# A change to a kernel

A Trainium2 kernel in Tile for eight cores. Each change is traced through the code before it is run; then its result is given, and at the end why.

## The reference

~~~python
import jax, jax.numpy as jnp
from jax import lax
import numpy as np
D_MODEL = 2048
BATCH = 1
SEQ = 512
DEPTH = 1
CTX_LEN = 256
GRID_W = 64
D_MIX = D_MODEL
GLA_HEADS = 4
GLA_DK = 128
GLA_DV = 256
GLA_KW = GLA_HEADS * GLA_DK
GLA_VW = GLA_HEADS * GLA_DV
GATE_RANK = 16
GATE_NORM = 16.0
CHUNK = 64
CONV_W = D_MIX - GLA_VW
CONV_K = 3
FFN_HIDDEN = -(-8 * D_MODEL // (3 * 256)) * 256
IN_COLS = 2 * GLA_KW + 2 * GLA_VW + 2 * GATE_RANK + 3 * CONV_W
EPS = 1e-6
kernel_name = "hymba_style_gla_shortconv_flow_block"
def rmsnorm(x, g):
    x32 = x.astype(jnp.float32)
    y = x32 * lax.rsqrt(jnp.mean(x32 * x32, axis=-1, keepdims=True) + EPS)
    return y.astype(x.dtype) * g
def modulate(h, shift, scale):
    return h * (1.0 + scale) + shift
def split_proj(p):
    sizes = [GLA_KW, GLA_KW, GLA_VW, GLA_VW, GATE_RANK, GATE_RANK, CONV_W, CONV_W, CONV_W]
    idx = np.cumsum(sizes)[:-1].tolist()
    return jnp.split(p, idx, axis=-1)
def gla_chunked(q, k, v, log_a, s0):
    b_, n, h, _ = q.shape
    dv = v.shape[-1]
    nc = n // CHUNK
    def blk(t):
        return t.reshape(b_, nc, CHUNK, h, t.shape[-1]).transpose(0, 3, 1, 2, 4)
    q, k, v, log_a = blk(q), blk(k), blk(v), blk(log_a)
    cum = jnp.cumsum(log_a, axis=3)
    last = cum[:, :, :, -1:, :]
    q_e = q * jnp.exp(cum)
    k_e = k * jnp.exp(-cum)
    tri = jnp.tril(jnp.ones((CHUNK, CHUNK), dtype=bool))
    scores = jnp.where(tri, jnp.einsum('bhnid,bhnjd->bhnij', q_e, k_e), 0.0)
    o_intra = jnp.einsum('bhnij,bhnjv->bhniv', scores, v)
    ds = jnp.einsum('bhnjd,bhnjv->bhndv', k * jnp.exp(last - cum), v)
    decay = jnp.exp(last[:, :, :, 0, :])
    def step(s, inp):
        d, u = inp
        return d[..., None] * s + u, s
    s_final, s_prev = lax.scan(step, s0, (jnp.moveaxis(decay, 2, 0), jnp.moveaxis(ds, 2, 0)))
    s_prev = jnp.moveaxis(s_prev, 0, 2)
    o = o_intra + jnp.einsum('bhnid,bhndv->bhniv', q_e, s_prev)
    return o.transpose(0, 2, 3, 1, 4).reshape(b_, n, h, dv), s_final
def gla_bidir(q, k, v, la_f, la_b, s0_f, s0_b):
    o_f, s_f = gla_chunked(q, k, v, la_f, s0_f)
    flip = lambda t: jnp.flip(t, axis=1)
    o_b, s_b = gla_chunked(flip(q), flip(k), flip(v), flip(la_b), s0_b)
    return o_f + flip(o_b), s_f, s_b
def gla_inputs(q, k, v, lf, lb, w_gf, b_gf, w_gb, b_gb):
    b_, n = q.shape[:2]
    heads = lambda t, d: t.reshape(b_, n, GLA_HEADS, d).astype(jnp.float32)
    qh = heads(q, GLA_DK) * (GLA_DK ** -0.5)
    kh = heads(k, GLA_DK)
    vh = heads(v, GLA_DV)
    la_f = heads(jax.nn.log_sigmoid((lf @ w_gf + b_gf).astype(jnp.float32)) / GATE_NORM, GLA_DK)
    la_b = heads(jax.nn.log_sigmoid((lb @ w_gb + b_gb).astype(jnp.float32)) / GATE_NORM, GLA_DK)
    return qh, kh, vh, la_f, la_b
def conv_grid(u, w):
    b_, n, ch = u.shape
    rows = n // GRID_W
    gp = jnp.pad(u.reshape(b_, rows, GRID_W, ch), ((0, 0), (0, 0), (CONV_K // 2, CONV_K // 2), (0, 0)))
    y = sum(w[j] * gp[:, :, j:j + GRID_W] for j in range(CONV_K))
    return y.reshape(b_, n, ch)
def conv_seq(u, w):
    n = u.shape[1]
    up = jnp.pad(u, ((0, 0), (CONV_K // 2, CONV_K // 2), (0, 0)))
    return sum(w[j] * up[:, j:j + n] for j in range(CONV_K))
def mix_output(o_gla, g, cb, cc, cx, conv_fn, conv_w, gla_g, w_out):
    b_, n = g.shape[:2]
    o32 = o_gla * lax.rsqrt(jnp.mean(o_gla * o_gla, axis=-1, keepdims=True) + EPS)
    o = (o32.astype(g.dtype) * gla_g).reshape(b_, n, GLA_VW) * jax.nn.silu(g)
    y_conv = cb * conv_fn(cc * cx, conv_w)
    return jnp.concatenate([o, y_conv], axis=-1) @ w_out
def swiglu(h, wg, wu, wd):
    return (jax.nn.silu(h @ wg) * (h @ wu)) @ wd
def setup_float32(seed: int = 0) -> dict:
    key = jax.random.key(0)
    ks = jax.random.split(key, 24)
    nrm = lambda k, shape, s: jax.random.normal(k, shape, jnp.float32) * s
    D, L = D_MODEL, DEPTH
    return {
        "x": nrm(ks[0], (BATCH, SEQ, D), 1.0),
        "c": nrm(ks[1], (BATCH, D), 1.0),
        "ctx": nrm(ks[2], (BATCH, CTX_LEN, D), 1.0),
        "c_ctx": nrm(ks[3], (D,), 1.0),
        "w_mod": nrm(ks[4], (L, D, 6 * D), 0.5 * D ** -0.5),
        "b_mod": nrm(ks[5], (L, 6 * D), 0.01),
        "norm1_g": 1.0 + nrm(ks[6], (L, D), 0.05),
        "norm2_g": 1.0 + nrm(ks[7], (L, D), 0.05),
        "w_in": nrm(ks[8], (L, D, IN_COLS), D ** -0.5),
        "w_gate_f": nrm(ks[9], (L, GATE_RANK, GLA_KW), GATE_RANK ** -0.5),
        "b_gate_f": nrm(ks[10], (L, GLA_KW), 0.1),
        "w_gate_b": nrm(ks[11], (L, GATE_RANK, GLA_KW), GATE_RANK ** -0.5),
        "b_gate_b": nrm(ks[12], (L, GLA_KW), 0.1),
        "gla_norm_g": 1.0 + nrm(ks[13], (L, GLA_DV), 0.05),
        "conv_w": nrm(ks[14], (L, CONV_K, CONV_W), CONV_K ** -0.5),
        "w_out": nrm(ks[15], (L, D_MIX, D), D_MIX ** -0.5),
        "w_ffn_gate": nrm(ks[16], (L, D, FFN_HIDDEN), D ** -0.5),
        "w_ffn_up": nrm(ks[17], (L, D, FFN_HIDDEN), D ** -0.5),
        "w_ffn_down": nrm(ks[18], (L, FFN_HIDDEN, D), FFN_HIDDEN ** -0.5),
        "final_g": 1.0 + nrm(ks[19], (D,), 0.05),
    }
def reference_float32(x, c, ctx, c_ctx, w_mod, b_mod, norm1_g, norm2_g, w_in, w_gate_f, b_gate_f,
              w_gate_b, b_gate_b, gla_norm_g, conv_w, w_out, w_ffn_gate, w_ffn_up, w_ffn_down,
              final_g):
    b_ = x.shape[0]
    for i in range(DEPTH):
        mx = jax.nn.silu(c) @ w_mod[i] + b_mod[i]
        mc = jax.nn.silu(c_ctx) @ w_mod[i] + b_mod[i]
        sh1, sc1, gt1, sh2, sc2, gt2 = [t[:, None, :] for t in jnp.split(mx, 6, axis=-1)]
        sh1c, sc1c, gt1c, sh2c, sc2c, gt2c = jnp.split(mc, 6, axis=-1)
        hc = modulate(rmsnorm(ctx, norm1_g[i]), sh1c, sc1c)
        qc, kc, vc, gc, lfc, lbc, cbc, ccc, cxc = split_proj(hc @ w_in[i])
        qh, kh, vh, la_f, la_b = gla_inputs(qc, kc, vc, lfc, lbc, w_gate_f[i], b_gate_f[i],
                                             w_gate_b[i], b_gate_b[i])
        s0 = jnp.zeros((b_, GLA_HEADS, GLA_DK, GLA_DV), jnp.float32)
        o_c, s_f, s_b = gla_bidir(qh, kh, vh, la_f, la_b, s0, s0)
        hx = modulate(rmsnorm(x, norm1_g[i]), sh1, sc1)
        q, k, v, g, lf, lb, cb, cc, cx = split_proj(hx @ w_in[i])
        qh, kh, vh, la_f, la_b = gla_inputs(q, k, v, lf, lb, w_gate_f[i], b_gate_f[i],
                                             w_gate_b[i], b_gate_b[i])
        o_x, _, _ = gla_bidir(qh, kh, vh, la_f, la_b, s_f, s_b)
        mix = mix_output(o_x, g, cb, cc, cx, conv_grid, conv_w[i], gla_norm_g[i], w_out[i])
        x_next = x + gt1 * mix
        h2 = modulate(rmsnorm(x_next, norm2_g[i]), sh2, sc2)
        x_next = x_next + gt2 * swiglu(h2, w_ffn_gate[i], w_ffn_up[i], w_ffn_down[i])
        if i < DEPTH - 1:
            mix_c = mix_output(o_c, gc, cbc, ccc, cxc, conv_seq, conv_w[i], gla_norm_g[i], w_out[i])
            ctx = ctx + gt1c * mix_c
            h2c = modulate(rmsnorm(ctx, norm2_g[i]), sh2c, sc2c)
            ctx = ctx + gt2c * swiglu(h2c, w_ffn_gate[i], w_ffn_up[i], w_ffn_down[i])
        x = x_next
    return rmsnorm(x, final_g)
_drawn_inputs = setup_float32
def setup_float32(seed=0):
    import zlib
    import numpy as np
    out = dict(_drawn_inputs(seed))
    spreads = {}
    factors = {'ctx': 3.25,
     'c_ctx': 4.959,
     'b_mod': 3.826,
     'norm2_g': 3.762,
     'w_gate_f': 3.641,
     'b_gate_f': 8.0,
     'w_gate_b': 3.18,
     'b_gate_b': 8.0,
     'gla_norm_g': 7.403}
    for name, (base, spread) in spreads.items():
        noise = np.random.default_rng([zlib.crc32(name.encode()), seed]).standard_normal(out[name].shape)
        drawn = base * np.exp(spread * noise) if base else spread * noise
        out[name] = __import__('jax').numpy.asarray(drawn.astype(out[name].dtype))
    for name, factor in factors.items():
        out[name] = (out[name] * factor).astype(out[name].dtype)
    return out
def setup_inputs():
    return {k: jnp.asarray(v).astype(jnp.bfloat16) for k, v in setup_float32(0).items()}
def reference(**inputs):
    out = reference_float32(**{k: v.astype(jnp.float32) for k, v in inputs.items()})
    return jax.tree.map(lambda v: v.astype(jnp.bfloat16), out)
~~~

## The kernel

This version passes the check below. Parts that the changes do not touch are left out, as marked.

~~~python
import concourse.bass as bass
from concourse import mybir
AX = ("core_a", "core_b", "hbm")
G = [list(range(8))]
ACT = mybir.ActivationFunctionType
ALU = mybir.AluOpType
BF = mybir.dt.bfloat16
F32 = mybir.dt.float32
D = 2048
EPS = 1e-6
def input_shard_spec():
    return {
# ... lines 13 to 24 left out
def kernel(tc, ins, outs):
    nc = tc.nc
    V, S, T, GP, SP = nc.vector, nc.scalar, nc.tensor, nc.gpsimd, nc.sync
    KB = 1024
    pid = SP.partition_id()
    pidg = GP.partition_id()
    from contextlib import ExitStack
    with ExitStack() as es:
        ar = es.enter_context(tc.sbuf_pool(name="arena", bufs=1))
        ps = es.enter_context(tc.psum_pool(name="psum", bufs=8))
        region = {"M": [172 * KB, 195 * KB], "E": [195 * KB, 208 * KB - 32], "L": [195 * KB, 208 * KB - 32],
                  "C": [164 * KB, 172 * KB], "A": [122 * KB, 148 * KB]}
        placed = {}
        def at(off, shape, dt, name, bufs=None):
            return ar.tile(shape, dt, name=name, tag=name, offset=off, bufs=bufs)
        def sb(shape, dt, name, bufs=1, r="M"):
            if name not in placed:
                n = 1
                for v_ in shape[1:]:
                    n *= v_
                n *= 4 if dt == F32 else 2
                n = (n + 31) // 32 * 32 * bufs
                placed[name] = region[r][0]
                region[r][0] += n
                assert region[r][0] <= region[r][1], (name, r, region)
            return at(placed[name], shape, dt, name, bufs)
        def pt(shape, dt=F32, name="ps"):
            return ps.tile(shape, dt, name=name, tag="ps")
        x_d = ins["x"].rearrange("o (t p) d -> p (o t) d", p=128)
        ctx_d = ins["ctx"].rearrange("o (t p) d -> p (o t) d", p=128)
        wm_d = ins["w_mod"].rearrange("o (k p) (g c) -> p (o k) g c", p=128, g=6)
        wi_d = ins["w_in"].rearrange("o (k p) c -> p (o k) c", p=128)
        wo_d = ins["w_out"].rearrange("o (k p) c -> p (o k) c", p=128)
        wg_d = ins["w_ffn_gate"].rearrange("o (k p) c -> p (o k) c", p=128)
        wu_d = ins["w_ffn_up"].rearrange("o (k p) c -> p (o k) c", p=128)
# ... lines 60 to 73 stand in the diff
        wA = at(24 * KB, [128, 16, 2, 256], BF, "wA")
        xr = at(40 * KB, [96, D], BF, "xr")
        def load_wA(k0, k1):
            for k in range(k0, k1, 4):
                for g in range(2):
                    SP.dma_start(out=wA[:, k : k + 4, g, :], in_=wm_d[:, k : k + 4, g, bass.ds(pid * 256, 256)])
        SP.dma_start(out=xr[0:64, :], in_=ins["x"].rearrange("o t d -> (o t) d")[bass.ds(pid * 64, 64), :])
        SP.dma_start(out=xr[64:96, :], in_=ins["ctx"].rearrange("o t d -> (o t) d")[bass.ds(pid * 32, 32), :])
        load_wA(0, 8)
        crow = sb([32, 128], BF, "crow")
        SP.dma_start(out=crow[0:16, :], in_=ins["c"].rearrange("o (k q) -> (o k) q", q=128))
        SP.dma_start(out=crow[16:32, :], in_=ins["c_ctx"].rearrange("(k q) -> k q", q=128))
        vrow = sb([22, 128], BF, "vrow")
        SP.dma_start(out=vrow[0:12, :], in_=ins["b_mod"].rearrange("o (g c) -> (o g) c", g=6)[:, bass.ds(pid * 256, 256)])
        load_wA(8, 16)
        w_in = {}
        wlr = at(72 * KB, [128, 16, 32], BF, "wlr")
        hcol = (pid // 2) * 128
        def load_in(name, off, col):
            w_in[name] = at(off, [128, 16, 128], BF, "w_" + name)
            for k in range(0, 16, 4):
                ld(w_in[name][:, k : k + 4, :], wi_d[:, k : k + 4, bass.ds(col, 128)])
# ... lines 96 to 98 left out
        GP.affine_select(out=identf[:], in_=identf[:], compare_op=ALU.not_equal, fill=1.0, base=0,
                         pattern=[[-1, 128]], channel_multiplier=1)
# ... lines 101 to 103 left out
        def rsqrt(o, i, tmp, scale=1.0):
            S.activation(tmp, i, ACT.Ln, scale=scale, bias=epsc[0 : i.shape[0], :])
            S.activation(o, tmp, ACT.Exp, scale=-0.5)
        GP.dma_start(out=vrow[12:14, :], in_=ins["norm1_g"].rearrange("o (i q) -> (o i) q", q=128))
        GP.dma_start(out=vrow[14:16, :], in_=ins["norm2_g"].rearrange("o (i q) -> (o i) q", q=128))
        GP.dma_start(out=vrow[16:17, :], in_=ins["b_gate_f"][:, :])
        GP.dma_start(out=vrow[17:18, :], in_=ins["b_gate_b"][:, :])
        GP.dma_start(out=vrow[18:19, :], in_=ins["gla_norm_g"][:, :])
        GP.dma_start(out=vrow[19:22, :], in_=ins["conv_w"].rearrange("o j c -> (o j) c"))
        wgt = sb([32, 2, 128], BF, "wgt")
        V.memset(wgt[:], 0.0)
        GP.dma_start(out=wgt[0:16, 0, :], in_=ins["w_gate_f"].rearrange("o r c -> (o r) c"))
        GP.dma_start(out=wgt[16:32, 1, :], in_=ins["w_gate_b"].rearrange("o r c -> (o r) c"))
# ... lines 117 to 119 left out
        GP.affine_select(out=maskf[:], in_=maskf[:], compare_op=ALU.is_ge, fill=0.0, base=0,
                         pattern=[[1, 128]], channel_multiplier=-1)
        GP.memset(maskf[0:64, 64:128], 0.0)
        GP.memset(maskb[:], 1.0)
        GP.affine_select(out=maskb[:], in_=maskb[:], compare_op=ALU.is_ge, fill=0.0, base=0,
                         pattern=[[-1, 128]], channel_multiplier=1)
# ... lines 126 to 135 left out
        GP.affine_select(out=sel4[:], in_=sel4[:], compare_op=ALU.is_ge, fill=0.0, base=0,
                         pattern=[[-2, 4]], channel_multiplier=1)
        GP.affine_select(out=sel4[:], in_=sel4[:], compare_op=ALU.is_ge, fill=0.0, base=1,
                         pattern=[[2, 4]], channel_multiplier=-1)
        bsel = sb([4, 4, 128], BF, "bsel", r="E")
        GP.memset(bsel[:], 1.0)
        GP.affine_select(out=bsel[:], in_=bsel[:], compare_op=ALU.is_equal, fill=0.0, base=0,
                         pattern=[[-1, 4], [0, 128]], channel_multiplier=1)
        hx = at(148 * KB, [128, 8, 16, 64], BF, "hx")
        hc = at(164 * KB, [128, 8, 16, 32], BF, "hc")
# ... lines 146 to 151 left out
        hm = at(104 * KB, [128, 16, 64], BF, "hm")
        hmc = at(106 * KB, [128, 16, 32], BF, "hmc")
# ... lines 154 to 174 left out
        pv = pt([128, 22], BF)
        T.transpose(pv[:], vrow[:], ident[0:22, 0:22])
        vec = sb([128, 22], F32, "vec")
        V.tensor_copy(vec[:], pv[:])
        bsc1 = sb([128, 2], F32, "bsc1")
        V.tensor_scalar_add(bsc1[:], vec[:, 2:4], 1.0)
        bsc2 = sb([128, 2], F32, "bsc2")
        V.tensor_scalar_add(bsc2[:], vec[:, 8:10], 1.0)
        nbg = sb([128, 2], F32, "nbg")
        V.tensor_scalar_mul(nbg[:], vec[:, 16:18], -1.0)
        pm = [[pt([128, 2], name="pm") for i in range(2)] for g in range(2)]
        for k in range(16):
            for g in range(2):
                for i in range(2):
                    T.matmul(pm[g][i][:], lhsT=wA[:, k, g, i * 128 : i * 128 + 128], rhs=csT[:, :, k],
                             start=k == 0, stop=k == 15)
        ab = sb([128, 2, 2, 2], F32, "ab")
        for i in range(2):
            V.tensor_scalar(ab[:, i, 0, :], pm[1][i][:], bsc1[:, i : i + 1], vec[:, 12 + i : 13 + i], ALU.add, ALU.mult)
            abl = V.tensor_scalar(ab[:, i, 1, :], pm[0][i][:], vec[:, i : i + 1], None, ALU.add)
        aball = sb([128, 8, 2, 2, 2], F32, "aball")
        i_wlr = ld(wlr[:], wi_d[:, :, 3072:3104], after=abl)
# ... lines 197 to 206 stand in the diff
        ld(rows[:, 0, :], ins["b_mod"][:, bass.ds(pid * 256 + 5 * D, 256)])
        ld(rows[:, 1, :], ins["final_g"].rearrange("(o c) -> o c", o=1))
        wm3 = at(0, [128, 16, 3, 256], BF, "wm3")
        for g in range(3):
            for k in range(0, 16, 4):
                ld(wm3[:, k : k + 4, g, :], wm_d[:, k : k + 4, 2 + g, bass.ds(pid * 256, 256)])
        with tc.collective(replica_groups=G, shared_outs=[hx[:], aball[:]], sems=3) as cc:
            n = [cc.remote_dma_broadcast_einops(hx[:, :, half * 8 : half * 8 + 8, :], hm[:, half * 8 : half * 8 + 8, :],
                                                remote_sem=cc.sems[half], repeat="R p k t -> S p R k t")
                 for half in range(2)]
            na = cc.remote_dma_broadcast_einops(aball[:].rearrange("p r i k w -> p r (i k w)"),
                                                ab[:].rearrange("p i k w -> p (i k w)"),
                                                remote_sem=cc.sems[2], repeat="R p f -> S p R f")
            for half in range(2):
                cc.wait_inc(cc.sems[half], n[half], acquire=[hx[:, :, half * 8 : half * 8 + 8, :]])
# ... lines 222 to 234 stand in the diff
        def relayout(w, src, c0, n):
            for k in range(16):
# ... lines 237 to 243 stand in the diff
        pw = pt([128, 512])
        for i in range(14):
            T.matmul(pw[:], lhsT=ident[:], rhs=hm[:, 0:8, :], start=True, stop=True)
        relayout(0, hx, 0, 512)
        v_sb = sb([128, 6, 128], BF, "v_sb", r="A")
        def proj_v(t0, nt):
            p = pt([128, nt, 128])
            for t in range(nt):
                for k in range(16):
                    T.matmul(p[:, t, :], lhsT=hT[:, k, (t0 + t) * 128 : (t0 + t) * 128 + 128], rhs=w_in["v"][:, k, :],
                             start=k == 0, stop=k == 15)
            S.copy(v_sb[:, t0 : t0 + nt, :], p[:])
        def proj(name, c0, n):
            p = pt([128, n])
# ... lines 258 to 266 stand in the diff
            cc.wait_inc(cc.sems[0], n0, acquire=[lT[:]])
            cc.wait_inc(cc.sems[1], n1, acquire=[hc[:]])
        wout = at(148 * KB, [128, 16, 256], BF, "wout")
        for k in range(0, 16, 4):
            ld(wout[:, k : k + 4, :], wo_d[:, k : k + 4, :])
        wgm = at(24 * KB, [128, 16, 640], BF, "wgm")
        wum = at(0, [128, 16, 640], BF, "wum")
        wgx = at(20 * KB, [128, 16, 128], BF, "wgx")
        wux = at(76 * KB, [128, 16, 128], BF, "wux")
# ... lines 276 to 281 stand in the diff
        gla = [dict() for _ in range(2)]
        for d in range(2):
            base = (100 + 11 * d) * KB
            for nm, off, w in [("zc", 0, 768), ("L", 3, 768), ("cum", 6, 768), ("eq", 9, 512)]:
                gla[d][nm] = at(base + off * KB, [128, w], F32, f"{nm}{d}")
            gla[d]["nla"], gla[d]["dd"], gla[d]["ekd"] = gla[d]["L"], gla[d]["zc"], gla[d]["zc"]
# ... lines 288 to 305 stand in the diff
                ddc = dd.rearrange("p (c t) -> p c t", t=64)
                last = cu[:, :, 63:64]
                S.activation(g["dec"][:, c0 // 64 : c0 // 64 + ch], last.rearrange("p c o -> p (c o)"), ACT.Exp,
                             scale=-1.0 / 16)
                lastb = last.to_broadcast([128, ch, 64])
                if d == 0:
                    V.tensor_tensor(ddc, cu, lastb, ALU.subtract)
# ... lines 313 to 322 stand in the diff
                    S.activation(g["ek"][:, 0:512], src[:, 0:512], ACT.Exp, scale=1.0 / 16)
        kT = sb([128, 768], BF, "kT", r="A")
        qT = sb([128, 512], BF, "qT", r="A")
        qe = [sb([128, 512], BF, f"qe{d}", r="A") for d in range(2)]
        ke = [sb([128, 512], BF, f"ke{d}", r="A") for d in range(2)]
        kd = [sb([128, 768], BF, f"kd{d}", r="A") for d in range(2)]
        kdt = [sb([128, 6, 128], BF, f"kdt{d}", r="A") for d in range(2)]
        sprev = [sb([128, 8, 128], BF, f"sprev{d}", r="A") for d in range(2)]
        scm = [sb([128, 4, 128], BF, f"scm{d}", r="A") for d in range(2)]
        dsp = [[None] * 12 for _ in range(2)]
        def k_evict(seg, p):
            c0, n = SEG[seg]
            sl = slice(c0, c0 + n)
            S.copy(kT[:, sl], p[:])
# ... lines 337 to 343 stand in the diff
            t0 = c0 // 128
            dp = None
            for d in range(2):
                pk = pt([128, nt, 128], BF)
                for t in range(nt):
                    T.transpose(pk[:, t, :], kd[d][:, c0 + t * 128 : c0 + t * 128 + 128], ident[:])
                V.tensor_copy(kdt[d][:, t0 : t0 + nt, :], pk[:])
                if dp is None or seg == 0:
                    dp = [pt([128, 4, 128]) for _ in range(2)]
                o = 2 * d if seg == 1 else 0
                for t in range(nt):
                    for e in range(2):
                        b = e * 64
                        dsp[d][c0 // 64 + 2 * t + e] = dp[e][:, o + t, :]
                        T.matmul(dp[e][:, o + t, :], lhsT=kdt[d][b : b + 64, t0 + t, :],
                                 rhs=v_sb[b : b + 64, t0 + t, :], start=True, stop=True)
        state = [None, None]
        seqs = ([8, 9, 10, 11] + list(range(8)), [11, 10, 9, 8] + list(range(7, -1, -1)))
        def recur(steps):
            for n in steps:
                for d in range(2):
                    c = seqs[d][n]
                    st = state[d]
                    if n >= 4:
                        S.copy(sprev[d][:, c, :], st[:])
                    if n == 11:
                        continue
                    new = sb([128, 128], F32, f"st{d}", bufs=3, r="A")
                    if st is None:
                        V.tensor_copy(new[:], dsp[d][c])
# ... lines 374 to 398 stand in the diff
            for t in range(4):
                T.matmul(psc[:, t, :], lhsT=ke[d][:, t * 128 : t * 128 + 128], rhs=qe[d][:, t * 128 : t * 128 + 128],
# ... lines 401 to 426 stand in the diff
            for t in range(4):
                T.matmul(po[:, t * 128 : t * 128 + 128], lhsT=v_sb[:, t, :], rhs=scm[d][:, t, :], start=first,
                         stop=False, skip_group_check=True)
                first = False
        for n in range(8):
            for d in range(2):
                c = n if d == 0 else 7 - n
                T.matmul(po[:, c * 64 : c * 64 + 64], lhsT=sprev[d][:, c, :], rhs=qe[d][:, c * 64 : c * 64 + 64],
                         start=False, stop=n == 7 and d == 1, skip_group_check=True)
        osq = sb([128, 512], BF, "osq", r="E")
        S.activation(osq[:], po[:], ACT.Square)
        og = [sb([128, 256], BF, f"og{h}", r="E") for h in range(2)]
        for h in range(2):
            V.scalar_tensor_tensor(og[h][:], po[:, h * 256 : h * 256 + 256], vec[:, 18:19],
                                   gs[:, h * 256 : h * 256 + 256], ALU.mult, ALU.mult)
        pss = pt([1, 512])
# ... lines 443 to 454 stand in the diff
        for g in range(3):
            for i in range(2):
                for k in range(16):
                    T.matmul(pr[:, g * 2 + i : g * 2 + i + 1], lhsT=wm3[:, k, g, i * 128 : i * 128 + 128],
                             rhs=csT[:, 0, k : k + 1], start=k == 0, stop=k == 15)
        gt1 = sb([128, 2], F32, "gt1")
        V.tensor_add(gt1[:], pr[:, 0:2], vec[:, 4:6])
        V.tensor_add(sh2o[:], pr[:, 2:4], vec[:, 6:8])
# ... lines 463 to 471 stand in the diff
            for t in range(4):
                T.transpose(p[:, t * 128 : t * 128 + 128], xown[:, t, i * 128 : i * 128 + 128], ident[:])
# ... lines 474 to 487 stand in the diff
        r4f = at(105 * KB, [4, 512], F32, "r4f")
        rsqrt(r4[:], p4[:], r4f[:])
        rb = at(101 * KB, [128, 4, 512], BF, "rb")
        for h4 in range(4):
            p = pt([128, 512])
            T.matmul(p[:], lhsT=bsel[:, h4, :], rhs=r4[:], start=True, stop=True)
            S.copy(rb[:, h4, :], p[:])
        xn = [sb([128, 2, 256], F32, f"xn{h}") for h in range(2)]
        mm = [sb([128, 2, 256], BF, f"mm{h}") for h in range(2)]
        ssr = [sb([1, 256], F32, f"ssr{h}") for h in range(2)]
# ... lines 498 to 512 stand in the diff
                xsq = sb([128, 256], BF, "xsq", bufs=2, r="E")
# ... lines 514 to 521 stand in the diff
                l += [(mall[h][:, :, :, 0:256], mm[h][:], "R p i f -> S p R i f"), (ss8[h][:], ssr[h][:], "R p f -> S (R p) f")]
# ... lines 523 to 528 stand in the diff
        wd = at(44 * KB, [128, 44, 256], BF, "wd")
        for k in range(0, 44, 4):
            ld(wd[:, k : k + 4, :], wd_d[:, k : k + 4, :])
        gt2b = sb([128, 256], F32, "gt2b")
        fgb = sb([128, 256], F32, "fgb")
        xtok = at(148 * KB, [128, 4, 256], F32, "xtok")
        def xtok_of(h):
            for t in range(2 * h, 2 * h + 2):
                p = pt([128, 256])
                for i in range(2):
                    T.transpose(p[:, i * 128 : i * 128 + 128], xn[t // 2][:, i, (t % 2) * 128 : (t % 2) * 128 + 128], identf[:])
                S.copy(xtok[:, t, :], p[:])
        def late_small():
            p = pt([128, 256])
            for k in range(16):
                T.matmul(p[:], lhsT=csT[:, 0, k : k + 1].to_broadcast([128, 128]), rhs=wgt2[:, k, :], start=k == 0, stop=False)
            T.matmul(p[:], lhsT=onesb[0:1, :], rhs=rows[:, 0, :], start=False, stop=True)
            S.copy(gt2b[:], p[:])
            p = pt([128, 256])
            T.matmul(p[:], lhsT=onesb[0:1, :], rhs=rows[:, 1, :], start=True, stop=True)
            S.copy(fgb[:], p[:])
        r2 = [sb([128, 256], F32, f"r2{h}") for h in range(2)]
        r2t = [sb([128, 128], F32, f"r2t{h}") for h in range(2)]
        def make_r2(h):
            p = pt([128, 256])
            T.matmul(p[:], lhsT=ones8[:], rhs=ss8[h][:], start=True, stop=True)
            rsqrt(r2[h][:], p[:], r2[h][:])
            half = bass.ds((pidg % 2) * 128, 128)
            GP.tensor_copy(h2t[h][:, :, 0:128], mall[h][:].rearrange("p r i t -> p (r i) t")[:, :, half])
            GP.tensor_copy(h2t[h][:, :, 128:129].rearrange("p (r i) o -> p r (i o)", i=2), sh2a[:])
            GP.tensor_copy(r2t[h][:], r2[h][:, half])
        acto = [sb([128, 5, 256], BF, f"acto{h}", r="L") for h in range(2)]
# ... lines 561 to 578 stand in the diff
                for k in range(16):
# ... lines 580 to 586 stand in the diff
                p = pt([128, 129])
                for k in range(16):
# ... lines 589 to 606 stand in the diff
                l += [(acta[h][:, :, 0:3, :], acto[h][:, 0:3, :], "R p j f -> S p R j f"),
                      (acta[h][:, :, 3:5, :], acto[h][:, 3:5, :], "R p j f -> S p R j f"),
                      (actx[h][:], actt[h][:], None)]
            exch(cc, l)
        pay = [sb([128, 129], F32, f"pay{t}", r="ML"[t // 2]) for t in range(4)]
        yall = [at(5 * t * KB, [128, 8, 129], F32, f"yall{t}") for t in range(4)]
        def down(t):
            h, ts = t // 2, slice((t % 2) * 128, (t % 2) * 128 + 128)
            p = pt([128, 256])
            n = 0
            for js in ([0, 1, 2], [3, 4]):
                for R in range(8):
                    for j in js:
                        T.matmul(p[:], lhsT=acta[h][:, R, j, ts], rhs=wd[:, R * 5 + j, :], start=n == 0, stop=False)
                        n += 1
            av = actx[h][:].rearrange("p (j e) t -> p j (e t)", e=2)
            for j in range(4):
                T.matmul(p[:], lhsT=av[:, j, ts], rhs=wd[:, 40 + j, :], start=False, stop=j == 3)
            y = sb([128, 256], F32, "y", bufs=4, r="L")
            V.tensor_mul(y[:], p[:], gt2b[:])
            V.tensor_add(y[:], y[:], xtok[:, t, :])
            yj = sb([128, 256], BF, "sg", bufs=3, r="L")
# ... lines 629 to 632 left out
        with tc.collective(replica_groups=G, shared_outs=[t[:] for t in yall], sems=4) as cc:
# ... lines 634 to 642 left out
~~~

## The check

Each version is built for the chip and then run in the instruction-level simulator with its race detector on. The run must end, and the outputs must be finite and agree with the reference within bounds. A version can fail by a data race, a semaphore race, a deadlock, NaN or inf, wrong values, a read of memory that it has not written, or a refusal by the build. The simulator fills memory that was never written with NaN and refuses most reads of bytes that still belong to an earlier tile. Tile gives a tile its slot at its first write; tiles of one tag take their slots in the order in which the code first writes them, while other ready work may be reordered; a deadlock over slots is found when the kernel is built.

## Change 1, to the kernel above

~~~diff
--- before.py
+++ after.py
@@ -60,14 +60,17 @@
         wd_d = ins["w_ffn_down"].rearrange("o (k p) c -> p (o k) c", p=128)
         out_d = outs[0].rearrange("o (t p) d -> p (o t) d", p=128)
         hist = []
+        def dep(after, before, sync=False):
+            c = mybir.DependencyClass.Sync if sync else mybir.DependencyClass.NoSync
+            r = mybir.DependencyReason.DATA if sync else mybir.DependencyReason.SCHED_ONLY
+            tc.add_manual_dep(after.ins, before.ins.name, mybir.DependencyInfo(c, r), reason="order by hand")
+        win = [6]
         def ld(out, in_, after=None):
             i = SP.dma_start(out=out, in_=in_)
-            if len(hist) >= 3:
-                tc.add_manual_dep(i.ins, hist[-3].ins.name, mybir.DependencyInfo(
-                    mybir.DependencyClass.Sync, mybir.DependencyReason.DATA), reason="window of loads")
+            if len(hist) >= win[0]:
+                dep(i, hist[-win[0]], True)
             if after is not None:
-                tc.add_manual_dep(i.ins, after.ins.name, mybir.DependencyInfo(
-                    mybir.DependencyClass.Sync, mybir.DependencyReason.DATA), reason="exchange first")
+                dep(i, after, True)
             hist.append(i)
             return i
         S.preload_act_table_set("natural_log_exp_and_others")
@@ -197,10 +200,11 @@
         load_in("v", 68 * KB, pid * 128 + 1024)
         load_in("k", 73 * KB, hcol + 512)
         load_in("q", 77 * KB, hcol)
-        load_in("cc", 81 * KB, pid * 128 + 4128)
-        load_in("cx", 85 * KB, pid * 128 + 5152)
-        load_in("cb", 89 * KB, pid * 128 + 3104)
-        load_in("g", 93 * KB, pid * 128 + 2048)
+        load_in("g", 81 * KB, pid * 128 + 2048)
+        win[0] = 4
+        load_in("cc", 85 * KB, pid * 128 + 4128)
+        load_in("cx", 89 * KB, pid * 128 + 5152)
+        load_in("cb", 93 * KB, pid * 128 + 3104)
         xown = sb([128, 4, 256], BF, "xown", r="E")
         ld(xown[:], x_d[:, :, bass.ds(pid * 256, 256)])
         rows = sb([1, 2, 256], BF, "rows")
@@ -222,13 +226,11 @@
             cc.wait_inc(cc.sems[2], na, acquire=[aball[:]])
         def vec_of(kind, w, t):
             return aball[:].rearrange("p r i k w -> p (r i) k w")[:, :, kind, w].unsqueeze(2).to_broadcast([128, 16, t])
-        ho = at(108 * KB, [128, 16, 96], BF, "ho")
-        for w, (src, o) in enumerate(((hm, ho[:, :, 0:64]), (hmc, ho[:, :, 64:96]))):
-            t = (64, 32)[w]
-            tmp = at((111 + 4 * w) * KB, [128, 16, t], F32, f"ho{w}")
-            GP.tensor_tensor(tmp[:], src[:], vec_of(0, w, t), ALU.mult)
-            GP.tensor_tensor(o, tmp[:], vec_of(1, w, t), ALU.add)
-        pl = pt([32, 96])
+        wla = at(108 * KB, [128, 2, 16, 32], BF, "wla")
+        b16 = at(110 * KB, [128, 2, 16], BF, "b16")
+        for w in range(2):
+            GP.tensor_tensor(wla[:, w], wlr[:], vec_of(0, w, 32), ALU.mult)
+            GP.tensor_copy(b16[:, w, :], aball[:].rearrange("p r i k w -> p (r i) k w")[:, :, 1, w])
         lown = sb([32, 96], BF, "lown")
         lT = sb([32, 8, 96], BF, "lT", r="A")
         hT = at(44 * KB, [128, 16, 768], BF, "hT")
@@ -237,7 +239,9 @@
                 R, i = divmod(k, 2)
                 o = hT[:, k, c0 : c0 + n].rearrange("p (r t) -> p r t", r=8)
                 a_, b_ = aball[:, R, i, 0, w : w + 1], aball[:, R, i, 1, w : w + 1]
-                if k % 3 == 2:
+                if w == 1:
+                    GP.tensor_scalar(o, src[:, :, k, :], a_, b_, ALU.mult, ALU.add)
+                elif k % 3 == 2:
                     S.activation(o, src[:, :, k, :], ACT.Identity, scale=a_, bias=b_)
                 else:
                     V.tensor_scalar(o, src[:, :, k, :], a_, b_, ALU.mult, ALU.add)
@@ -258,9 +262,17 @@
             for k in range(16):
                 T.matmul(p[:], lhsT=w_in[name][:, k, :], rhs=hT[:, k, c0 : c0 + n], start=k == 0, stop=k == 15)
             return p
+        proj_v(0, 4)
+        pl = pt([32, 98])
+        for w, (src, c0, c1) in enumerate(((hm, 0, 64), (hmc, 64, 96))):
+            for k in range(16):
+                T.matmul(pl[:, c0:c1], lhsT=wla[:, w, k, :], rhs=src[:, k, :], start=k == 0, stop=k == 15)
         for k in range(16):
-            T.matmul(pl[:], lhsT=wlr[:, k, :], rhs=ho[:, k, :], start=k == 0, stop=k == 15)
-        S.mul(lown[:], pl[:], -1.0)
+            T.matmul(pl[:, 96:98], lhsT=wlr[:, k, :], rhs=b16[:, :, k], start=k == 0, stop=k == 15)
+        nlb = sb([32, 2], F32, "nlb")
+        V.tensor_scalar_mul(nlb[:], pl[:, 96:98], -1.0)
+        V.tensor_scalar(lown[:, 0:64], pl[:, 0:64], -1.0, nlb[:, 0:1], ALU.mult, ALU.add)
+        V.tensor_scalar(lown[:, 64:96], pl[:, 64:96], -1.0, nlb[:, 1:2], ALU.mult, ALU.add)
         with tc.collective(replica_groups=G, shared_outs=[lT[:], hc[:]], sems=2) as cc:
             n0 = cc.remote_dma_broadcast_einops(lT[:], lown[:], remote_sem=cc.sems[0], repeat="R p f -> S p R f")
             n1 = cc.remote_dma_broadcast_einops(hc[:], hmc[:], remote_sem=cc.sems[1], repeat="R p k t -> S p R k t")
@@ -276,6 +288,7 @@
         def load_ffn(dst, src, c0, c1):
             for k in range(0, 16, 4):
                 ld(dst[:, k : k + 4, c0:c1], src[:, k : k + 4, bass.ds(pid * 640 + c0, c1 - c0)])
+        win[0] = 3
         load_ffn(wgm, wg_d, 0, 256)
         load_ffn(wgm, wg_d, 256, 640)
         SEG = [(0, 512), (512, 256)]
@@ -288,18 +301,20 @@
             gla[d]["suf"] = gla[d]["L"]
             gla[d]["ek"] = gla[d]["cum"] if d == 0 else gla[d]["L"]
             gla[d]["dec"] = sb([128, 12], F32, f"dec{d}")
+        def softplus():
+            last = None
+            for seg, (c0, n) in enumerate(SEG):
+                for d in range(2):
+                    p = pt([128, n])
+                    T.matmul(p[:], lhsT=wgt[:, d, :], rhs=lT[:, :, 0:64] if seg == 0 else lT[:, :, 64:96], start=True, stop=True)
+                    last = S.activation(gla[d]["nla"][:, c0 : c0 + n], p[:], ACT.Softplus, bias=nbg[:, d : d + 1])
+            dep(S.preload_act_table_set("natural_log_exp_and_others"), last, True)
         def gates(seg):
             c0, n = SEG[seg]
             sl = slice(c0, c0 + n)
             ch = n // 64
             for d in range(2):
                 g = gla[d]
-                p = pt([128, n])
-                T.matmul(p[:], lhsT=wgt[:, d, :], rhs=lT[:, :, 0:64] if seg == 0 else lT[:, :, 64:96], start=True, stop=True)
-                V.tensor_scalar(g["zc"][:, sl], p[:], nbg[:, d : d + 1], 40.0, ALU.add, ALU.min)
-                S.activation(g["zc"][:, sl], g["zc"][:, sl], ACT.Exp)
-                S.activation(g["L"][:, sl], g["zc"][:, sl], ACT.Ln, bias=1.0)
-                V.scalar_tensor_tensor(g["nla"][:, sl], p[:], nbg[:, d : d + 1], g["L"][:, sl], ALU.add, ALU.max)
                 V.tensor_tensor_scan(g["cum"][:, sl], smask[:, 0:n], g["nla"][:, sl], 0.0, ALU.mult, ALU.add)
                 cu = g["cum"][:, sl].rearrange("p (c t) -> p c t", t=64)
                 dd = g["dd"][:, sl]
@@ -313,10 +328,10 @@
                     S.activation(g["ekd"][:, sl], dd, ACT.Exp, scale=1.0 / 16)
                     src = g["cum"]
                 else:
-                    GP.tensor_tensor(dd, g["cum"][:, sl], g["nla"][:, sl], ALU.subtract)
+                    V.tensor_tensor(dd, g["cum"][:, sl], g["nla"][:, sl], ALU.subtract)
+                    S.activation(g["ekd"][:, sl], dd, ACT.Exp, scale=-1.0 / 16)
                     if seg == 0:
                         V.tensor_tensor(g["suf"][:, 0:512].rearrange("p (c t) -> p c t", t=64), lastb, ddc, ALU.subtract)
-                    S.activation(g["ekd"][:, sl], dd, ACT.Exp, scale=-1.0 / 16)
                     src = g["suf"]
                 if seg == 0:
                     S.activation(g["eq"][:], src[:, 0:512], ACT.Exp, scale=-1.0 / 16)
@@ -337,7 +352,7 @@
             for d in range(2):
                 GP.tensor_mul(kd[d][:, sl], kT[:, sl], gla[d]["ekd"][:, sl])
                 if seg == 0:
-                    V.tensor_mul(ke[d][:], kT[:, sl], gla[d]["ek"][:, 0:512])
+                    GP.tensor_mul(ke[d][:], kT[:, sl], gla[d]["ek"][:, 0:512])
         def k_states(seg):
             c0, n = SEG[seg]
             nt = n // 128
@@ -374,25 +389,19 @@
                     else:
                         V.scalar_tensor_tensor(new[:], st[:], gla[d]["dec"][:, c : c + 1], dsp[d][c], ALU.mult, ALU.add)
                     state[d] = new
-        proj_v(0, 4)
-        k_proj_x = proj("k", 0, 512)
+        softplus()
+        gates(1)
         gates(0)
-        k_evict(0, k_proj_x)
+        k_evict(0, proj("k", 0, 512))
+        relayout(1, hc, 512, 256)
+        proj_v(4, 2)
+        k_evict(1, proj("k", 512, 256))
         pq = proj("q", 0, 512)
         S.mul(qT[:], pq[:], 128 ** -0.5)
-        relayout(1, hc, 512, 256)
-        proj_v(4, 2)
-        k_proj_c = proj("k", 512, 256)
-        gates(1)
-        k_evict(1, k_proj_c)
+        k_states(1)
+        recur(range(0, 4))
         for d in range(2):
             V.tensor_mul(qe[d][:], qT[:], gla[d]["eq"][:])
-        pcc = proj("cc", 0, 512)
-        ccs = sb([128, 512], F32, "ge", r="C")
-        S.copy(ccs[:], pcc[:])
-        pcx = proj("cx", 0, 512)
-        k_states(1)
-        recur(range(0, 4))
         k_states(0)
         for d in range(2):
             psc = pt([128, 4, 128])
@@ -401,26 +410,11 @@
                          start=True, stop=True)
             m = (maskf, maskb)[d]
             V.tensor_tensor(scm[d][:], psc[:], m[:].unsqueeze(1).to_broadcast([128, 4, 128]), ALU.mult)
-        up = sb([128, 8, 66], F32, "up", r="C")
-        GP.memset(up[:], 0.0)
-        V.tensor_mul(up[:, :, 1:65], pcx[:].rearrange("p (r w) -> p r w", w=64), ccs[:].rearrange("p (r w) -> p r w", w=64))
-        recur(range(4, 12))
-        yv = sb([128, 8, 64], F32, "yv", r="C")
-        S.mul(yv[:], up[:, :, 1:65], vec[:, 20:21])
-        V.scalar_tensor_tensor(yv[:], up[:, :, 0:64], vec[:, 19:20], yv[:], ALU.mult, ALU.add)
-        V.scalar_tensor_tensor(yv[:], up[:, :, 2:66], vec[:, 21:22], yv[:], ALU.mult, ALU.add)
-        pcb = proj("cb", 0, 512)
-        yc = sb([128, 512], BF, "yc", r="E")
-        V.tensor_mul(yc[:], pcb[:], yv[:].rearrange("p r w -> p (r w)"))
-        mc = at(68 * KB, [128, 8, 512], BF, "mc")
-        mo = [at((156 + 4 * h) * KB, [128, 8, 256], BF, f"mo{h}") for h in range(2)]
-        with tc.collective(replica_groups=G, shared_outs=[mc[:]], sems=1) as cc:
-            n = cc.remote_dma_broadcast_einops(mc[:], yc[:], remote_sem=cc.sems[0], repeat="R p f -> S p R f")
-            cc.wait_inc(cc.sems[0], n, acquire=[mc[:]])
         pg = proj("g", 0, 512)
         gs = sb([128, 512], BF, "gs", r="C")
-        S.activation(gs[:], pg[:], ACT.Silu)
-        S.preload_act_table_set("natural_log_exp_and_others")
+        silu = S.activation(gs[:], pg[:], ACT.Silu)
+        dep(S.preload_act_table_set("natural_log_exp_and_others"), silu, True)
+        recur(range(4, 12))
         po = pt([128, 512])
         first = True
         for d in range(2):
@@ -443,12 +437,32 @@
         T.matmul(pss[:], lhsT=onesb[:, 0:1], rhs=osq[:], start=True, stop=True)
         oss = sb([1, 512], F32, "oss", r="E")
         S.copy(oss[:], pss[:])
+        mo = [at((156 + 4 * h) * KB, [128, 8, 256], BF, f"mo{h}") for h in range(2)]
         oss8 = sb([8, 512], F32, "oss8")
         def exch(cc, items):
             n = [cc.remote_dma_broadcast_einops(dst, src, remote_sem=cc.sems[i], repeat=pat or "R p f -> S p R f")
                  for i, (dst, src, pat) in enumerate(items)]
             for i, (dst, src, pat) in enumerate(items):
                 cc.wait_inc(cc.sems[i], n[i], acquire=[dst])
+        with tc.collective(replica_groups=G, shared_outs=[oss8[:], mo[0][:], mo[1][:]], sems=3) as cc:
+            exch(cc, [(mo[0][:], og[0][:], None), (oss8[:], oss[:], "R p f -> S (R p) f"), (mo[1][:], og[1][:], None)])
+        pcc = proj("cc", 0, 512)
+        ccs = sb([128, 512], F32, "ge", r="C")
+        S.copy(ccs[:], pcc[:])
+        pcx = proj("cx", 0, 512)
+        up = sb([128, 8, 66], F32, "up", r="C")
+        GP.memset(up[:], 0.0)
+        V.tensor_mul(up[:, :, 1:65], pcx[:].rearrange("p (r w) -> p r w", w=64), ccs[:].rearrange("p (r w) -> p r w", w=64))
+        yv = sb([128, 8, 64], F32, "yv", r="C")
+        S.mul(yv[:], up[:, :, 1:65], vec[:, 20:21])
+        V.scalar_tensor_tensor(yv[:], up[:, :, 0:64], vec[:, 19:20], yv[:], ALU.mult, ALU.add)
+        V.scalar_tensor_tensor(yv[:], up[:, :, 2:66], vec[:, 21:22], yv[:], ALU.mult, ALU.add)
+        pcb = proj("cb", 0, 512)
+        yc = [sb([128, 256], BF, f"yc{h}", r="E") for h in range(2)]
+        for h in range(2):
+            V.tensor_mul(yc[h][:], pcb[:, h * 256 : h * 256 + 256],
+                         yv[:].rearrange("p r w -> p (r w)")[:, h * 256 : h * 256 + 256])
+        mc = [at((68 + 4 * h) * KB, [128, 8, 256], BF, f"mc{h}") for h in range(2)]
         sh2a = sb([128, 8, 2], F32, "sh2a")
         sh2o = sb([128, 2], F32, "sh2o")
         pr = pt([128, 6])
@@ -463,9 +477,8 @@
         s2 = sb([128, 2], F32, "s2")
         V.tensor_add(s2[:], pr[:, 4:6], bsc2[:])
         V.tensor_mul(s2[:], s2[:], vec[:, 14:16])
-        with tc.collective(replica_groups=G, shared_outs=[oss8[:], mo[0][:], mo[1][:], sh2a[:]], sems=4) as cc:
-            exch(cc, [(oss8[:], oss[:], "R p f -> S (R p) f"), (mo[0][:], og[0][:], None), (mo[1][:], og[1][:], None),
-                      (sh2a[:], sh2o[:], None)])
+        with tc.collective(replica_groups=G, shared_outs=[mc[0][:], mc[1][:], sh2a[:]], sems=3) as cc:
+            exch(cc, [(mc[0][:], yc[0][:], None), (mc[1][:], yc[1][:], None), (sh2a[:], sh2o[:], None)])
         xT = at(164 * KB, [128, 2, 512], BF, "xT")
         for i in range(2):
             p = pt([128, 512], BF)
@@ -474,14 +487,7 @@
             S.copy(xT[:, i, :], p[:])
         load_ffn(wum, wu_d, 0, 256)
         load_ffn(wum, wu_d, 256, 640)
-        for k in range(0, 16, 8):
-            ld(wgx[:, k : k + 8, :], wg_d[:, k : k + 8, bass.ds(hcol + 5120, 128)])
-            ld(wux[:, k : k + 8, :], wu_d[:, k : k + 8, bass.ds(hcol + 5120, 128)])
         pmix = [pt([128, 512]) for _ in range(2)]
-        for i in range(2):
-            for R in range(8):
-                T.matmul(pmix[i][:], lhsT=wout[:, 8 + R, i * 128 : i * 128 + 128], rhs=mc[:, R, :], start=R == 0,
-                         stop=False, skip_group_check=True)
         p4 = pt([4, 512])
         T.matmul(p4[:], lhsT=sel4[:], rhs=oss8[:], start=True, stop=True)
         r4 = at(100 * KB, [4, 512], BF, "r4")
@@ -498,15 +504,21 @@
         ss8 = [sb([8, 256], F32, f"ss8{h}") for h in range(2)]
         mall = [at(83 * KB + 512 + 8448 * h, [128, 8, 2, 264], BF, f"mall{h}") for h in range(2)]
         h2t = [at((152 * KB, 166 * KB + 512)[h], [128, 16, 129], BF, f"h2t{h}") for h in range(2)]
-        def outproj(h):
+        for h in range(2):
             hs = slice(h * 256, h * 256 + 256)
             for R in range(8):
                 V.tensor_mul(mo[h][:, R, :], mo[h][:, R, :], rb[:, R // 2, hs])
+            for i in range(2):
+                for R in range(8):
+                    T.matmul(pmix[i][:, hs], lhsT=wout[:, R, i * 128 : i * 128 + 128], rhs=mo[h][:, R, :],
+                             start=h == 0 and R == 0, stop=False, skip_group_check=True)
+        for h in range(2):
+            hs = slice(h * 256, h * 256 + 256)
             p1 = pt([1, 256])
             for i in range(2):
                 for R in range(8):
-                    T.matmul(pmix[i][:, hs], lhsT=wout[:, R, i * 128 : i * 128 + 128], rhs=mo[h][:, R, :], start=False,
-                             stop=R == 7, skip_group_check=True)
+                    T.matmul(pmix[i][:, hs], lhsT=wout[:, 8 + R, i * 128 : i * 128 + 128], rhs=mc[h][:, R, :],
+                             start=False, stop=R == 7, skip_group_check=True)
                 V.scalar_tensor_tensor(xn[h][:, i, :], pmix[i][:, hs], gt1[:, i : i + 1], xT[:, i, hs], ALU.mult, ALU.add)
                 S.mul(mm[h][:, i, :], xn[h][:, i, :], s2[:, i : i + 1])
             for i in range(2):
@@ -514,8 +526,6 @@
                 S.activation(xsq[:], xn[h][:, i, :], ACT.Square)
                 T.matmul(p1[:], lhsT=onesb[:, 0:1], rhs=xsq[:], start=i == 0, stop=i == 1)
             S.copy(ssr[h][:], p1[:])
-        outproj(0)
-        outproj(1)
         with tc.collective(replica_groups=G, shared_outs=[t[:] for t in ss8] + [t[:, :, :, 0:256] for t in mall], sems=4) as cc:
             l = []
             for h in range(2):
@@ -523,6 +533,9 @@
             exch(cc, l)
         for h in range(2):
             GP.tensor_copy(mall[h][:, :, :, 256:257].rearrange("p r i o -> p r (i o)"), sh2a[:])
+        for k in range(0, 16, 8):
+            ld(wgx[:, k : k + 8, :], wg_d[:, k : k + 8, bass.ds(hcol + 5120, 128)])
+            ld(wux[:, k : k + 8, :], wu_d[:, k : k + 8, bass.ds(hcol + 5120, 128)])
         wgt2 = at(156 * KB + 512, [128, 16, 256], BF, "wgt2")
         for k in range(0, 16, 4):
             ld(wgt2[:, k : k + 4, :], wm_d[:, k : k + 4, 5, bass.ds(pid * 256, 256)])
@@ -561,18 +574,19 @@
         actt = [sb([128, 128], BF, f"actt{h}", r="L") for h in range(2)]
         acta = [at((100 + 20 * h) * KB, [128, 8, 5, 256], BF, f"acta{h}") for h in range(2)]
         actx = [at((140 + 2 * h) * KB, [128, 8, 128], BF, f"actx{h}") for h in range(2)]
+        silus = []
         def glu(o, pg_, pu_, n, r):
             bi = sb([128, 2], F32, "bi", bufs=2, r="L")
             V.tensor_copy(bi[:, 0:1], pg_[:, n : n + 1])
             tg = sb([128, 256], F32, "y", bufs=4, r="L")
             V.tensor_mul(tg[:, 0:n], pg_[:, 0:n], r)
             sg = sb([128, 256], BF, "sg", bufs=3, r="L")
-            S.activation(sg[:, 0:n], tg[:, 0:n], ACT.Silu, bias=bi[:, 0:1])
+            silus.append(S.activation(sg[:, 0:n], tg[:, 0:n], ACT.Silu, bias=bi[:, 0:1]))
             V.tensor_copy(bi[:, 1:2], pu_[:, n : n + 1])
             tu = sb([128, 256], F32, "y", bufs=4, r="L")
             V.tensor_mul(tu[:, 0:n], pu_[:, 0:n], r)
             V.scalar_tensor_tensor(o, tu[:, 0:n], bi[:, 1:2], sg[:, 0:n], ALU.add, ALU.mult)
-        def ffn_up(h, j):
+        def ffn_mm(h, j):
             pr_ = []
             for w in (wgm, wum):
                 p = pt([128, 257])
@@ -580,7 +594,11 @@
                     T.matmul(p[:], lhsT=w[:, k, j * 128 : j * 128 + 128], rhs=mall[h][:, k // 2, k % 2, 0:257], start=k == 0,
                              stop=k == 15)
                 pr_.append(p)
+            return pr_
+        def ffn_glu(h, j, pr_):
             glu(acto[h][:, j, :], pr_[0], pr_[1], 256, r2[h][:])
+        def ffn_up(h, j):
+            ffn_glu(h, j, ffn_mm(h, j))
         def ffn_tail(h):
             pr_ = []
             for w in (wgx, wux):
@@ -589,18 +607,20 @@
                     T.matmul(p[:], lhsT=w[:, k, :], rhs=h2t[h][:, k, :], start=k == 0, stop=k == 15)
                 pr_.append(p)
             glu(actt[h][:], pr_[0], pr_[1], 128, r2t[h][:])
+        first = ffn_mm(0, 0)
+        make_r2(0)
+        make_r2(1)
+        ffn_glu(0, 0, first)
+        for j in range(1, 5):
+            ffn_up(0, j)
         xtok_of(0)
         xtok_of(1)
-        make_r2(0)
-        make_r2(1)
-        for j in range(5):
-            ffn_up(0, j)
         ffn_tail(0)
         late_small()
         for j in range(5):
             ffn_up(1, j)
         ffn_tail(1)
-        S.preload_act_table_set("natural_log_exp_and_others")
+        dep(S.preload_act_table_set("natural_log_exp_and_others"), silus[-1], True)
         with tc.collective(replica_groups=G, shared_outs=[t[:] for t in acta + actx], sems=6) as cc:
             l = []
             for h in range(2):
~~~

### Trace

1. Hunks in order.
 - `dep` helper and `win = [6]`: the load window is variable.
 - `g` weights move to 81 KB, `cc`/`cx`/`cb` to 85/89/93 KB; `win` 4.
 - `ho` and its temporaries replaced by `wla` (108 KB) and `b16` (110 KB).
 - `relayout` for w == 1 goes to `GP.tensor_scalar`.
 - `proj_v(0, 4)` moves up; `pl` becomes [32, 98]; new `nlb`.
 - `win` 3 before the FFN loads.
 - `softplus()` replaces exp/ln in `gates`; in the d = 1 branch the subtraction goes to V and the `ekd` activation moves above `suf`.
 - `ke` multiply to GP.
 - Order of gates, projections, states, recurrence changed; conv block moved later; `recur(range(4, 12))` after `gs`.
 - `mo` exchange before the conv; `yc`, `mc` split by half; `sh2a` joins the `mc` exchange.
 - `wgx`/`wux` loads later; `pmix` starts with the `mo` half.
 - `ffn_mm`/`ffn_glu` split, `silus` list, `xtok_of` later.

2. Load window. `if len(hist) >= win[0]: dep(i, hist[-win[0]], True)`: at `win` 6 the seventh load waits on the first; after a switch to 4, the next waits on the fourth last. Every edge points to an earlier load, so these edges alone form no cycle.

3. Weight slots. Each is 16·128·2 = 4096 bytes: g 81–85, cc 85–89, cx 89–93, cb 93–97 KB. No pair overlaps. `mall[0]` is 83.5–91.75 KB and `mall[1]` 91.75–100 KB; their exchange follows `outproj` work, which needs `mc`, which needs the cc, cx and cb projections. The later placement is thus behind the readers by data as well as by tile release.

4. Low-rank algebra. Before, `ho = hm * a + b` and `pl = wlr^T ho`. Now `wla = wlr * a` per k, `pl[:, c0:c1]` sums `wla^T src`, and columns 96:98 sum `wlr^T b16`. In `vec_of(0, w, 32)` the factor is [128, 16, 32], the shape of `wlr`. The bias `b16[:, w, k]` gives column 96 + w. Then `lown = -pl + nlb`, with `nlb = -pl[:, 96:98]`: the same value as `-(pl + bias)`. It closes.

5. Do the three groups in the one `pl` bank damage each other? The first runs k = 0..15 on 0:64, then 64:96 starts, then 96:98. Each `start` clears only bits, and by the Trainium skill's PSUM page the data stay; earlier groups have finished adding. The GP ops touch SBUF only (`wla`, `b16`, `aball`, `wlr`), so the engine rule holds as well.

6. `relayout(1, hc, 512, 256)` writes `hT` columns 512:768 on GP with [128, 1] F32 scalars, from SBUF to SBUF. `proj_v(4, 2)` and `proj("k", 512, 256)` come after it. The writer comes first; closed.

7. PSUM slots of tag `ps`, eight. `softplus` uses four short ones. `k_states(1)` holds two `dp` until `recur(range(0, 4))`, which stands before `k_states(0)`. `k_states(0)` makes 4 `dp` that live until the later `recur`; in between come two `pk`, two `psc` and `pg`, each freed by its own eviction. At most 4 plus a few are live, and nothing before `recur` needs a ninth. No cycle.

8. `softplus()`. For each seg and d, the matmul gives z on `lT` and `S.activation(... ACT.Softplus, bias=nbg)` writes `nla` = L. `lown` was negated and `nbg` is the negated bias, so softplus of the negative gate is -log_sigmoid, as before. Columns 0:512 and 512:768 of both L tiles are written before `gates(1)` and `gates(0)`. The scan reads L and writes `cum`. Closed.

9. `gates`, d = 0: `V.tensor_tensor(ddc, cu, lastb, ALU.subtract)`, then `S.activation(g["ekd"][:, sl], dd, ACT.Exp, scale=1.0 / 16)`, `src = g["cum"]`. Nothing reads `dd` afterwards. Fine.

10. `gates`, d = 1, seg = 0. Does `suf` still read the difference? The aliases: `gla[d]["nla"], gla[d]["dd"], gla[d]["ekd"] = gla[d]["L"], gla[d]["zc"], gla[d]["zc"]`. So `dd` and `ekd` are the same bytes, zc1. The new order is:
 - `V.tensor_tensor(dd, g["cum"][:, sl], g["nla"][:, sl], ALU.subtract)`: zc1 = cum − nla.
 - `S.activation(g["ekd"][:, sl], dd, ACT.Exp, scale=-1.0 / 16)`: in place, zc1 = exp(−(cum − nla)/16).
 - `V.tensor_tensor(g["suf"]..., lastb, ddc, ALU.subtract)`: `ddc` is a view of zc1, so it reads the exponential.
 Tile keeps read-after-write order as the code has it, so V waits for S and reads the overwritten bytes, with no race. Before the change the `suf` subtraction stood between the two.

11. Numbers for that. Let nla be 1.5 throughout a chunk: cum at t is 1.5(t + 1), last = 96. At t = 0 the difference is 0, exp = 1, suf = 95 against the right 96. At t = 32: difference 48, exp(−3) = 0.05, suf = 95.95 against 48. At t = 63: difference 94.5, exp = 0.003, suf = 96.0 against 1.5. Then `eq = exp(-suf/16)` at t = 63 is exp(−6) = 0.0025 instead of 0.91, and `ek` is 403 instead of 1.1. All are finite.

12. Where it goes. `qe[1]` and `ke[1]` take `eq` and `ek`. The within-chunk scores lose the decay between positions, and the carried-state product `sprev[1]`·`qe[1]` is scaled down by up to hundreds. Both add into `po`, so the backward half of the GLA output is wrong on every head slice and core. The normalisation and a `gla_norm_g` scaled by 7.403 carry it into `mix`. Seg 1 skips `suf`, so the context states remain right.

13. The remaining places. C region: gs 1024 + ge 2048 + up 2112 + yv 2048 = 7232 of 8192 bytes. E: `yc` split in two 512-byte tiles, the sum unchanged. M grows by `nlb`, 32 bytes. `mc` halves are 4 KB each at 68 and 72 KB, after the v and k projections. In `pmix` the single `start` (h = 0, R = 0) clears the bank's bits; the h = 1 columns are then overwritten on their first matmul and added to afterwards, and the `mc` matmuls add. The rb multiply reads `mo` after its acquire. `ffn_mm(0, 0)` reads `mall` and column 256, written by GP earlier. Nothing fails here.

14. Weighing: step 10 is certain on every schedule, since the dependencies themselves force the wrong order, and raises no error. No certain build refusal, hang or race is found ahead of it. The forecast is a complete run with finite outputs that miss the reference, through `suf` of the backward direction.

Verdict before the run: it gives wrong values (chance of passing: 4 in 100).

### Result

The version gave wrong values.

~~~text
AssertionError: relative error 5.759171e-01 > 2e-2
assert 0.575917098020465 < 0.02
~~~

## Trying a fix

Step 10 found it: in `gates`, `ekd` and `dd` alias, so `suf` reads exponentials. The message's relative error 0.5759 against the bound 2e-2 is that finite damage through backward `eq` and `ek`. The repair must put the `suf` subtraction before the in-place `Exp`.

~~~diff
--- before.py
+++ after.py
@@ -330,7 +330,7 @@
                 else:
                     V.tensor_tensor(dd, g["cum"][:, sl], g["nla"][:, sl], ALU.subtract)
-                    S.activation(g["ekd"][:, sl], dd, ACT.Exp, scale=-1.0 / 16)
                     if seg == 0:
                         V.tensor_tensor(g["suf"][:, 0:512].rearrange("p (c t) -> p c t", t=64), lastb, ddc, ALU.subtract)
+                    S.activation(g["ekd"][:, sl], dd, ACT.Exp, scale=-1.0 / 16)
                     src = g["suf"]
                 if seg == 0:
~~~

With `suf` reading `ddc` first, the `Exp` waits for that read and then overwrites zc1, which only the `kd` product reads afterwards. No bytes, slots or semaphores are added. The remaining risk is a second value fault hidden under the large error, for instance in the folded low-rank product or in Softplus; the algebra of both closes, so a pass is likely. Chance of passing: 88 in 100.

The patched version passed the check.

The run confirms the diagnosis and the patch, not on a chip: `suf` now reads `ddc` before the `Exp` overwrites it, so the fault is cured. It gives up the change's early `ekd` activation in the d = 1 branch for seg 0 and keeps the rest, with no order beyond what the shared bytes need; seg 1 skips `suf`, so its order stays as it was. The try's "must" holds only while `ekd` and `dd` share bytes: separate bytes for `ekd` of d = 1 would keep the early order, but room for them is not shown.

## Why change 1 failed

The rule comes from the code: `dd` and `ekd` name one tile, and Tile keeps reads after writes in the written order, so a read placed below an in-place write gets the new value and no race is reported. Before the change, the `suf` subtraction stood above the activation and took the old value. A chip would be harmed too, since the dependencies force the same wrong order there; not run.

The trace in hindsight. The forecast was right. Step 10 decided it, by the alias and the new order; step 11's figures recompute.

Step 3 names `outproj`, a function that the change removes; its work now stands inline and still needs `mc`, so the conclusion of the step holds.

Step 7 is false in "until the later `recur`; in between come two `pk`": the `pk` tiles are allocated inside `k_states(0)`, the first before any of its `dp`, so only the second comes in between. Its "4 `dp`" is right: `dp is None or seg == 0` makes two per direction, 4 in all for seg 0.

Step 13 rests on left-out lines for the E and M totals. The patched version allocates the same tiles and passed, so the build accepted them, and no second fault in the change's other hunks showed in this check.

To carry over. When a change moves an instruction past another in a kernel with aliased tile names, resolve each name to its tile and check that an in-place write has not moved ahead of a read that needs the old value.
